# A change to a kernel

A Trainium2 kernel in raw Bass. Each change is traced through the code before it is run; then its result is given, and at the end why.

## The inputs

From the reference program:

~~~python
D_MODEL = 1024
BATCH = 1
SEQ = 512
DEPTH = 1
GRID_W = 64
CTX_LEN = 256
DA_HEADS = 4
DA_HEAD_DIM = 64
DA_V_DIM = 2 * DA_HEAD_DIM
DA_WIDTH = DA_HEADS * DA_V_DIM
HG_HEADS = 4
HG_HEAD_DIM = 128
HG_WIDTH = HG_HEADS * HG_HEAD_DIM
MIX_WIDTH = DA_WIDTH + HG_WIDTH
IN_WIDTH = 3 * DA_WIDTH + 5 * HG_WIDTH
SPLITS = (DA_WIDTH, 2 * DA_WIDTH, 3 * DA_WIDTH, 3 * DA_WIDTH + HG_WIDTH,
          3 * DA_WIDTH + 2 * HG_WIDTH, 3 * DA_WIDTH + 3 * HG_WIDTH, 3 * DA_WIDTH + 4 * HG_WIDTH)
CTX_KV_END = 3 * DA_WIDTH + 3 * HG_WIDTH
CTX_SPLITS = (DA_WIDTH, 2 * DA_WIDTH, 2 * DA_WIDTH + HG_WIDTH, 2 * DA_WIDTH + 2 * HG_WIDTH)
CHUNK = 64
Q_BLOCK = 128
N_EXPERTS = 16
CAPACITY_FACTOR = 2
EXPERT_FF = 1024
ROPE_THETA = 10000.0
NORM_EPS = 1e-6
N_MIXERS = 3
N_LAYERS_A = len(range(0, DEPTH, N_MIXERS))
N_LAYERS_B = len(range(1, DEPTH, N_MIXERS))
N_LAYERS_C = len(range(2, DEPTH, N_MIXERS))
RMS_EPS = 1e-6
D_FF = 4 * D_MODEL
CONV_W = 4
GDN_DK = 128
GDN_DV = 128
def setup_inputs(seed=0):
    out = dict(first_inputs(seed))
    for name, value in second_inputs(seed + 1).items():
        if name != "x":
            out[name + "_2"] = value
    return out
def setup_inputs(seed=0):
    import zlib
    import numpy as np
    out = dict(_drawn_inputs(seed))
    spreads = {}
    factors = {'norm_post_ffn': 3.047,
     'norm_mix_g_2': 3.326,
     'norm_mlp_g_2': 11.962,
     'gdn_o_norm_g_2': 18.12,
     'final_norm_g_2': 7.689}
    for name, (base, spread) in spreads.items():
        noise = np.random.default_rng([zlib.crc32(name.encode()), seed]).standard_normal(out[name].shape)
        drawn = base * np.exp(spread * noise) if base else spread * noise
        out[name] = jnp.asarray(drawn.astype(out[name].dtype))
    for name, factor in factors.items():
        out[name] = (out[name] * factor).astype(out[name].dtype)
    return out
~~~

## The kernel

This version passes the check below. Parts that the changes do not touch are left out, as marked.

~~~python
import math
import numpy as np
import concourse.bass as bass
import concourse.mybir as mybir
F32 = mybir.dt.float32
F32R = mybir.dt.float32r
U8 = mybir.dt.uint8
ALU = mybir.AluOpType
ACT = mybir.ActivationFunctionType
AX = mybir.AxisListType
P = 128
D = 1024
KD = D // P
T = 512
TC = 256
TT = T // P
CT = TC // P
TA = T + TC
AT = TA // P
COLS = 512
GRID_W = 64
HEADS = 4
# ... lines 23 to 26 left out
CAP = 2 * T // EXPERTS
FF = 1024
D_FF = 4096
GH = 8
CONV_W = 4
LEVELS = [1, 2, 4, 8, 16, 32, 64]
KB = 1024
V_C, V_CCTX, V_PREMIX, V_PREFFN, V_MIX2, V_MLP2, V_BADA, V_LB = 0, 8, 16, 24, 32, 40, 48, 96
V_ROWS = 112
# ... lines 36 to 39 left out
def shape_constants():
    i = np.arange(P)
    ident = np.eye(P, dtype=np.float32)
# ... lines 43 to 49 left out
    after = (i[:, None] > i[None, :]).astype(np.float32)
    half = HD // 2
# ... lines 52 to 54 left out
    ang_c = (t % GRID_W).astype(np.float32)[:, None] * inv_freq
    ang = np.concatenate([ang_r, ang_r, ang_c, ang_c] * 2, axis=-1).T.astype(np.float32)
    slot = np.broadcast_to(np.arange(1, CAP + 1, dtype=np.float32), (P, CAP))
    slot_col = (i % CAP + 1).astype(np.float32)[:, None]
    table = np.concatenate([ident, rot, upto, after, np.cos(ang), np.sin(ang), slot, slot_col], axis=1)
    masks = []
    for L in LEVELS:
        b = i // L
        masks.append((b[:, None] % 2 == 0) & (b[None, :] == b[:, None] + 1))
    up = np.stack(masks, axis=1).astype(np.float32)
# ... lines 65 to 71 stand in the diff
TABLE = 4 * P + 2 * T + CAP + 1
def allocate(nc):
    base = (nc.sbuf_base + 31) // 32 * 32
    def place(name, shape, at, dtype=F32):
        return nc.alloc_sbuf_tensor_at(name, shape, dtype, offset=base + at)
    m = Shared()
    m.ring = place("ring", [P, RING, KD, COLS], 0)
    m.table = place("table", [P, TABLE], 64 * KB)
    m.ident = m.table[:, 0:P]
    m.rot = m.table[:, P:2 * P]
    m.upto = m.table[:, 2 * P:3 * P]
    m.after = m.table[:, 3 * P:4 * P]
    m.cos = m.table[:, 4 * P:4 * P + T]
    m.sin = m.table[:, 4 * P + T:4 * P + 2 * T]
# ... lines 86 to 93 stand in the diff
    at += 256
    m.a1 = place("a1", [P, KD, 2], at)
    m.a2 = place("a2", [P, KD], at + 64)
    m.ones = place("ones", [P, P], at + 96)
    at += 96 + 512
    m.silu_c = place("silu_c", [P, KD, 32], at)
    at += KD * 32 * 4
    gates = at
    m.gate1 = place("gate1", [P, D], at)
    m.gate2 = place("gate2", [P, D], at + 4 * KB)
# ... lines 104 to 109 left out
    def arena(name, shape, kb, dtype=F32):
        size = int(np.prod(shape[1:])) * (1 if dtype == U8 else 4)
        assert kb * KB + size <= 122 * KB + 0, name
        return place(name, shape, work + int(kb * KB), dtype)
    def scratch(name, shape, kb, dtype=F32):
        return place(name, shape, kb * KB, dtype)
    def small(name, shape, at, dtype=F32):
        return place(name, shape, gates + at, dtype)
    m.arena, m.scratch, m.small = arena, scratch, small
    m.bank = nc.alloc_psum_tensor("bank", [P, 8, COLS], F32)
    return m
def slab_source(I, s):
    def cut(w, n, r=0):
        return w[r * D:(r + 1) * D, n * COLS:(n + 1) * COLS].rearrange("(k p) n -> p k n", p=P)
# ... lines 124 to 151 left out
def stream(eng, m, I, first, last, freed=None):
# ... lines 153 to 168 left out
        mm = pe.matmul(out, x, y, start=(start and i == 0), stop=(stop and i == 2))
    return mm
def chain(eng, sem):
    count = [0]
    def link(ins):
        count[0] += 1
        ins.then_inc(sem, 1)
# ... lines 176 to 184 left out
def add_bias(dve, m, src, half):
    b = m.vecs[:, V_BADA + 24 * half:V_BADA + 24 * half + 16].unsqueeze(2).to_broadcast([P, 16, 2])
    return dve.tensor_tensor(m.mod[:, 16 * half:16 * half + 16, :], src.rearrange("p (n s) -> p n s", s=2), b, ALU.add)
def modulation(nc, m, I):
    rows = m.arena("vec_rows", [V_ROWS, P], 72)
# ... lines 190 to 196 stand in the diff
    ss = m.arena("ss1", [P, AT], 86)
    sd = m.arena("sd1", [P, AT], 86.125)
    rstd = m.arena("rstd1", [P, AT], 86.25)
    bank = m.bank
# ... lines 201 to 204 left out
    staged = m.arena("ada_rows1", [P, COLS], 73.5)
# ... lines 206 to 216 left out
    with nc.Block() as block:
        @block.sync
        def _(sp):
            spans = [("c", V_C), ("norm_pre_mix", V_PREMIX), ("norm_pre_ffn", V_PREFFN),
                     ("norm_mix_g_2", V_MIX2), ("norm_mlp_g_2", V_MLP2), ("b_ada", V_BADA)]
            for name, at in spans:
                src = I[name].rearrange("o (k p) -> (o k) p", p=P)
                sp.dma_start(rows[at:at + src.shape[0], :], src).then_inc(rows_in, 16)
            sp.dma_start(rows[V_CCTX:V_CCTX + KD, :], I["c_ctx"].rearrange("(k p) -> k p", p=P)).then_inc(rows_in, 16)
            sp.dma_start(rows[V_LB:V_ROWS, :], I["hg_lower_bound"].rearrange("l d (h p) -> (l d h) p", p=P)).then_inc(rows_in, 16)
            sp.dma_start(conv_rows[:, :], I["gdn_conv_w_2"][0].rearrange("j (k p) -> (j k) p", p=P)).then_inc(rows_in, 16)
            sp.dma_start(m.table[:, :], I["k_table"]).then_inc(table_in, 16)
            sp.dma_start(x[:, 0:CT, :], I["ctx"][0].rearrange("(t p) d -> p t d", p=P)).then_inc(x_in[0], 16)
            sp.dma_start(x[:, CT:AT, :], I["x"][0].rearrange("(t p) d -> p t d", p=P)).then_inc(x_in[1], 16)
            stream(sp, m, I, 0, 4)
            sp.dma_start(wide_masks[:, :, :], I["k_masks"].rearrange("p (n q) -> p n q", q=P)).then_inc(masks_in, 16)
            stream(sp, m, I, S_IN, S_IN + 2, lambda s: (ada_done, s + 1))
        @block.gpsimd
        def _(pool):
            pool.memset(sc[:, :, :], 0.0).then_inc(silu_zero, 1)
            pool.memset(m.eps[:, :], EPS).then_inc(consts_set, 1)
            pool.memset(m.ones[:, :], 1.0).then_inc(consts_set, 1)
# ... lines 239 to 241 left out
        def _(pe):
# ... lines 243 to 245 left out
            pe.transpose(bank[:, 0, V_CONV:V_ALL], conv_rows[:, :], m.ident[0:CONV_W * 24, 0:CONV_W * 24]).then_inc(vecs_turned, 1)
# ... lines 247 to 258 left out
        def _(act):
            act.wait_ge(vecs_ready, 1)
            act.activation(sig[:, :], m.vecs[:, V_C:V_C + 16], ACT.Sigmoid).then_inc(sig_ready, 1)
            for t in range(AT):
                act.wait_ge(x_in[0 if t < CT else 1], 16)
# ... lines 264 to 266 left out
            act.wait_ge(squares, AT)
            act.wait_ge(consts_set, 2)
            act.activation(sd[:, :], ss[:, :], ACT.Sqrt, bias=m.eps[:, :], scale=1.0 / D).then_inc(roots, 1)
# ... lines 270 to 291 left out
def hidden_transposed(nc, m, I):
    bank, hT, xn = m.bank, m.hT, m.xn1
# ... lines 294 to 296 left out
    with nc.Block() as block:
# ... lines 298 to 315 left out
        def _(act):
            for k in range(KD):
                act.wait_ge(turned, k + 1)
                act.activation(hT[:, k, 0:TC], bank[:, 2 * (k % 4) + 1, 0:TC], ACT.Identity,
                               scale=m.a1[:, k, 1:2], bias=m.mod[:, k, 1:2]).then_inc(ctx_out, 1)
def project_in(nc, m, I):
    bank = m.bank
# ... lines 323 to 325 left out
    NB = len(bufs)
    units = []
    quarters = []
    for s, (name, major, ctx) in enumerate((("qT", 1, 0), ("kT", 1, 1), ("v", 0, 1), ("zf", 1, 1), ("zb", 1, 1),
                                            ("hv", 0, 1), ("hqT", 1, 0), ("hg", 0, 0))):
        dst = m.proj[name]
# ... lines 332 to 346 left out
    product = m.sem("in_product")
# ... lines 348 to 355 left out
    with nc.Block() as block:
# ... lines 357 to 404 left out
        def _(dve):
            def rest(q):
# ... lines 407 to 423 left out
    bank, q, k = m.bank, m.proj["qT"], m.proj["kT"]
# ... lines 425 to 481 left out
def attention(nc, m, I):
    bank, q, k, v, out = m.bank, m.proj["qT"], m.proj["kT"], m.proj["v"], m.mix_da
# ... lines 484 to 504 left out
    with nc.Block() as block:
# ... lines 506 to 535 left out
        def _(act):
# ... lines 537 to 543 left out
            for n in range(-1, N + 2):
                if n + 1 < N:
                    exp_of(n + 1, 0)
                if 0 <= n < N:
# ... lines 548 to 550 left out
                    act.activation(a2[:, :], e[:, n % 2, 1, :], ACT.Copy, scale=rl[:, n, 1:2]).then_inc(second_ready, 1)
                if n + 1 < N:
                    exp_of(n + 1, 1)
                if n >= 2:
# ... lines 555 to 557 left out
                    act.activation(out[:, t, h * P:(h + 1) * P], bank[:, 6 + w % 2, 0:P], ACT.Copy).then_inc(pv_out, 1)
                if 1 <= n <= N:
                    w = n - 1
                    act.wait_ge(turned, w + 1)
                    act.activation(aT[:, w % 2, :].rearrange("p (a n) -> p a n", a=2), bank[:, 4:6, 0:HALF],
                                   ACT.Copy).then_inc(diffT_ready, 1)
        @block.vector
        def _(dve):
# ... lines 566 to 570 left out
            for n in range(-1, N):
# ... lines 572 to 580 left out
                if n >= 0:
# ... lines 582 to 584 left out
                    dve.scalar_tensor_tensor(out=a[:, n % 2, :], in0=e[:, n % 2, 0, :], scalar=ri[:, n, 0:1], in1=a2[:, :],
                                             op0=ALU.mult, op1=ALU.add).then_inc(diff_ready, 1)
def forget_gates(nc, m, I):
    z = (m.proj["zf"], m.proj["zb"])
    diff = m.arena("lb_diff", [P, 8], 0)
    lb = m.arena("lb", [P, 8], 0.125)
    rest = m.arena("lb_rest", [P, 8], 0.25)
# ... lines 592 to 597 stand in the diff
    gp = m.arena("gate_norm", [P, 2, D], 14)
    gates_in = m.sem("gates_in")
    rest_done = m.rest_done
    sel_ready, rows_out, rest_out = m.sem("row_select_ready"), m.sem("ada_rows_out2"), m.sem("ada_rest_out")
    rest_step = m.sem("rest_step")
    bank = m.bank
    with nc.Block() as block:
# ... lines 605 to 611 left out
        def _(pe):
# ... lines 613 to 620 left out
            for n in range(16):
                g = 2 + n // 4
                mm = pe.matmul(bank[:, 6, 2 * n:2 * n + 2], staged[:, g // 4, (n % 4) * P:(n % 4 + 1) * P],
                               m.ident[:, 32 * (g % 4):32 * (g % 4) + 2], start=True, stop=True)
            mm.then_inc(rest_out, 1)
        @block.scalar
        def _(act):
            act.wait_ge(diff_ready, 1)
# ... lines 629 to 634 stand in the diff
            dve.tensor_tensor(diff[:, :], m.vecs[:, V_LB:V_LB + 8], m.vecs[:, V_LB + 8:V_LB + 16], ALU.subtract).then_inc(diff_ready, 1)
            dve.wait_ge(sig_ready, 1)
            dve.tensor_scalar(rest[:, :], lb[:, :], -1.0, 1.0, ALU.mult, ALU.add).then_inc(lb_step, 1)
            dve.wait_ge(lb_step, 1)
            for d in range(2):
# ... lines 640 to 646 stand in the diff
            dve.tensor_tensor(staged[:, :, :], m.rest_first[:, :, :], bank[:, 0:2, :], ALU.add).then_inc(rows_out, 1)
            dve.wait_ge(rest_out, 1)
            for half, (gate, b) in enumerate(((m.gate1, 2), (m.gate2, 4))):
                link(dve.tensor_tensor(gate[:, :], bank[:, b:b + 2, :].rearrange("p a n -> p (a n)"), gb[:, half, :], ALU.add))
                dve.tensor_tensor(gate[:, :], gate[:, :], gp[:, half, :], ALU.mult)
            dve.wait_ge(rest_out, 2)
# ... lines 653 to 807 stand in the diff
    ss = m.arena("mix_ss", [P, 2, nu], 120.5)
    sd = m.arena("mix_sd", [P, 2, nu], 120.75)
    rstd = m.arena("mix_rstd", [P, 2, nu], 121)
# ... lines 811 to 821 left out
    def wide(v):
        return v.unsqueeze(2).to_broadcast([P, nu, P])
    with nc.Block() as block:
        @block.sync
        def _(sp):
            sp.dma_start(w[:, 0, :], I["da_subln"].partition_broadcast(P)).then_inc(w_in, 16)
            sp.dma_start(w[:, 1, :], I["hg_norm"].partition_broadcast(P)).then_inc(w_in, 16)
            sp.wait_ge(w_in, 32)
# ... lines 830 to 841 stand in the diff
            act.activation(sq[:, 0], da[:, :, :], ACT.Square).then_inc(squared, 1)
            act.activation(sg[:, :, :], hg[:, :, :], ACT.Sigmoid).then_inc(silu_ready, 1)
            act.wait_ge(o_ready, 1)
            act.activation(sq[:, 1], bank[:, 0:TT, :], ACT.Square).then_inc(squared, 1)
            act.wait_ge(summed, 2)
            act.activation(sd[:, :, :], ss[:, :, :], ACT.Sqrt, bias=m.eps[:, :], scale=1.0 / P).then_inc(rooted, 1)
# ... lines 848 to 852 left out
        def _(dve):
# ... lines 854 to 856 left out
            for i in range(2):
                dve.wait_ge(squared, i + 1)
                dve.tensor_reduce(ss[:, i, :], heads(sq[:, i]), AX.X, ALU.add).then_inc(summed, 1)
# ... lines 860 to 867 left out
def turn_features(nc, m, tag, sources, dst, scale=None, shift=None, loads=None):
    bank = m.bank
    turned = m.sem(f"{tag}_turned")
    out = [m.sem(f"{tag}_out{i}") for i in range(2)]
    with nc.Block() as block:
# ... lines 873 to 883 left out
        def _(act):
            for k in range(0, KD, 2):
                act.wait_ge(turned, k + 1)
                if scale is None:
                    act.activation(dst[:, k, :], bank[:, k, :], ACT.Copy).then_inc(out[0], 1)
                elif shift is None:
                    act.activation(dst[:, k, :], bank[:, k, :], ACT.Copy, scale=scale[:, k:k + 1]).then_inc(out[0], 1)
                else:
                    act.activation(dst[:, k, :], bank[:, k, :], ACT.Identity, scale=scale[:, k:k + 1],
                                   bias=shift[:, k:k + 1]).then_inc(out[0], 1)
        @block.vector
        def _(dve):
            for k in range(1, KD, 2):
                dve.wait_ge(turned, k + 1)
                if scale is None:
                    dve.tensor_copy(dst[:, k, :], bank[:, k, :]).then_inc(out[1], 1)
                elif shift is None:
                    dve.tensor_scalar(dst[:, k, :], bank[:, k, :], scale[:, k:k + 1], None, ALU.mult).then_inc(out[1], 1)
                else:
                    dve.tensor_scalar(dst[:, k, :], bank[:, k, :], scale[:, k:k + 1], shift[:, k:k + 1],
                                      ALU.mult, ALU.add).then_inc(out[1], 1)
def rows_of(t, k):
    return [t[:, i, k * P:(k + 1) * P] for i in range(TT)]
def turn_mix(nc, m, I):
    turn_features(nc, m, "mixT", [rows_of(m.mix_da, k) for k in range(4)] + [rows_of(m.proj["hg"], k) for k in range(4)], m.mixT)
def residual(nc, m, I, tag, x, xn, products, loads, x_in=None, gate=None, part=None):
    bank = m.bank
    junk = m.arena(f"{tag}_square", [P, 2, D], 16)
    st = m.arena(f"{tag}_stats", [P, 6, TT], 121.5)
    add = m.arena(f"{tag}_add", [P, 2, D], 24)
    def name(n):
        return m.sem(f"{tag}_{n}")
# ... lines 916 to 918 left out
    def total(t):
        return bank[:, 2 * t:2 * t + 2, :].rearrange("p a n -> p (a n)") if part is None else part[:, t, :]
    with nc.Block() as block:
# ... lines 922 to 928 left out
        def _(act):
            def norm(t, src, row, squares, roots):
                act.activation(junk[:, t % 2, :], src, ACT.Square, accum_out=st[:, row, t:t + 1]).then_inc(squares, 1)
                act.wait_ge(squares, t + 1)
                act.activation(st[:, row + 1, t:t + 1], st[:, row, t:t + 1], ACT.Sqrt, bias=m.eps[:, :],
                               scale=1.0 / D).then_inc(roots, 1)
# ... lines 935 to 944 left out
        def _(dve):
# ... lines 946 to 958 left out
            for t in range(TT):
                src = total(t)
# ... lines 961 to 963 left out
                if gate is not None:
# ... lines 965 to 970 left out
                    src = add[:, t % 2, :]
# ... lines 972 to 975 left out
def project_out(nc, m, I):
# ... lines 977 to 991 left out
def turn_ffn(nc, m, I):
    turn_features(nc, m, "h2T", [rows_of(m.xn2, k) for k in range(KD)], m.h2T, m.a2[:, :], m.mod[:, 16:24, 0],
                  loads=lambda sp: stream(sp, m, I, S_EXP, S_EXP + SLOTS))
def route(nc, m, I):
    bank = m.bank
    E = EXPERTS
# ... lines 998 to 1002 left out
    left = m.arena("aff_left", [E, T], 90)
    chosen = m.arena("chosen", [E, T], 92)
    place = m.arena("place", [E, T], 83)
    ones = m.arena("ones_row", [E, T], 85)
# ... lines 1007 to 1058 left out
def experts(nc, m, I):
    bank = m.bank
    H = CAP
# ... lines 1062 to 1086 left out
    at = {slab: S_EXP + n for n, slab in enumerate(EXPERT_SLABS)}
# ... lines 1088 to 1091 left out
    with nc.Block() as block:
# ... lines 1093 to 1173 left out
        def _(act):
            def take_in(i):
                act.wait_ge(gathered, i + 1)
                for k in range(4):
                    ins = act.activation(xin[:, k, :], bank[:, 0, k * P:(k + 1) * P], ACT.Identity,
                                         scale=m.a2[:, k:k + 1], bias=m.mod[:, 16 + k, 0:1])
# ... lines 1180 to 1209 left out
        def _(dve):
# ... lines 1211 to 1217 left out
            def take_in(i):
                dve.wait_ge(gathered, i + 1)
                for k in range(4, KD):
                    ins = dve.tensor_scalar(xin[:, k, :], bank[:, 1, (k - 4) * P:(k - 3) * P], m.a2[:, k:k + 1],
# ... lines 1222 to 1237 left out
            for e in range(EXPERTS + 1):
# ... lines 1239 to 1251 left out
                if e:
                    i, r = divmod(e - 1, 2)
                    for half in range(2):
                        dst = slice(r * H, (r + 1) * H), slice(half * COLS, (half + 1) * COLS)
# ... lines 1256 to 1271 left out
def gdn_project(nc, m, I):
    bank = m.bank
# ... lines 1274 to 1276 left out
    NB = len(bufs)
# ... lines 1278 to 1292 left out
    with nc.Block() as block:
# ... lines 1294 to 1299 left out
        def _(pe):
            def both(k, cols):
# ... lines 1302 to 1334 left out
        def _(dve):
            def rest(q):
# ... lines 1337 to 1402 left out
def gdn_norms(nc, m, I):
    bank = m.bank
    NQ = 2 * GH
    order = list(range(GH, 2 * GH)) + list(range(GH))
    sq = m.arena("gdn_square", [P, 4, T], 112)
# ... lines 1408 to 1421 left out
    v_turned, k_turned = m.sem("gdn_v_turned"), m.sem("gdn_k_turned")
# ... lines 1423 to 1531 left out
def gdn_pairs(nc, m, I):
    bank = m.bank
    NB = TT * 2
# ... lines 1535 to 1546 left out
    with nc.Block() as block:
        @block.gpsimd
        def _(pool):
            for n in range(-1, NB):
                b = n + 1
                if b < NB:
# ... lines 1553 to 1558 left out
                    pool.tensor_tensor(m.negA[:, b], m.after.unsqueeze(1).to_broadcast([P, 4, P]),
                                       m.neg_beta[:, c, hs].unsqueeze(2).to_broadcast([P, 4, P]), ALU.mult).then_inc(nb_ready, 1)
# ... lines 1561 to 1566 left out
                pool.tensor_tensor(m.qkT[:, b], m.qkT[:, b], m.upto.unsqueeze(1).to_broadcast([P, 4, P]), ALU.mult).then_inc(masked, 1)
                rows = m.vtok[:, c, hh * COLS:(hh + 1) * COLS]
# ... lines 1569 to 1609 left out
def gdn_inverse(nc, m, I):
    bank = m.bank
    B = P // 2
# ... lines 1613 to 1615 left out
    NB = TT * 2
    X = m.arena("inv_X", [P, 2, 4 * B], 112)
    masks = m.arena("inv_masks", [P, len(LEVELS), 2, B], 114, U8)
    ident = m.arena("inv_ident", [P, B], 115)
    pair = m.scratch("inv_pair", [P, NB, 2, 4, B], 16)
    last = len(LEVELS) - 1
    rounds = [(l, b) for l in range(last + 1) for b in range(NB)]
    masks_set, ident_set, pair_set = m.sem("inv_masks_set"), m.sem("inv_ident_set"), m.sem("inv_pair_set")
# ... lines 1624 to 1626 left out
    def half(d):
        return slice(d * B, (d + 1) * B)
    def head(h):
        return slice(h * B, (h + 1) * B)
    with nc.Block() as block:
        @block.sync
        def _(sp):
            sp.dma_start(w[:, :], I["gdn_o_norm_g_2"].partition_broadcast(P)).then_inc(w_in, 16)
        @block.gpsimd
# ... lines 1636 to 1642 stand in the diff
            pool.wait_ge(w_in, 16)
            for t in range(TT):
                pool.wait_ge(sig, t + 1)
# ... lines 1646 to 1648 left out
                pool.tensor_tensor(heads, heads, w[:, :].unsqueeze(1).to_broadcast([P, GH, P]), ALU.mult)
# ... lines 1650 to 1697 left out
        def _(act):
            act.wait_ge(ident_set, 1)
            act.activation(pair[:, NB // 2:, :, :, :].rearrange("p b s h c -> p (b s h) c"),
                           ident[:, :].unsqueeze(1).to_broadcast([P, 4 * NB, B]), ACT.Copy).then_inc(pair_set, 1)
            for n in range(len(rounds) - NB):
                l, b = rounds[n + NB]
                rows = slice(0, P if l < last else B)
# ... lines 1705 to 1707 left out
                act.activation(X[rows, n % 2, :], bank[rows, n % 2, 0:4 * B], ACT.Copy).then_inc(x_out, 1)
# ... lines 1709 to 1734 left out
def gdn_scan(nc, m, I):
    bank = m.bank
    NB = TT * 2
    S = m.arena("gdn_state", [P, 2, COLS], 112)
# ... lines 1739 to 1743 left out
    def cut(h):
        return slice(h * P, (h + 1) * P)
    with nc.Block() as block:
# ... lines 1747 to 1783 left out
        def _(act):
            for c in range(TT):
# ... lines 1786 to 1791 left out
                for g in range(2 if c else 0):
# ... lines 1793 to 1795 left out
                    for h in range(4):
                        ins = act.activation(oi[:, g, cut(h)], bank[:, 2 + g, cut(h)], ACT.Copy,
                                             scale=m.decays[:, 0, c, 4 * g + h:4 * g + h + 1])
                    ins.then_inc(oi_ready, 1)
        @block.vector
        def _(dve):
            for c in range(TT):
                for g in range(2 if c else 0):
                    dve.wait_ge(ks_ready, 2 * (c - 1) + g + 1)
                    for h in range(4):
                        v = m.vtok[:, c, cut(4 * g + h)]
                        ins = dve.scalar_tensor_tensor(out=v, in0=bank[:, g, cut(h)],
# ... lines 1808 to 1817 left out
                for g in range(2):
# ... lines 1819 to 1822 left out
                    elif c < TT - 1:
                        dve.wait_ge(qs_ready, n - 1)
                        dve.wait_ge(s_ready, n - 1)
                        for h in range(4):
                            ins = dve.scalar_tensor_tensor(out=S[:, g, cut(h)], in0=S[:, g, cut(h)],
# ... lines 1828 to 1839 left out
def gdn_gate(nc, m, I):
    o, gate = m.vtok, m.gate
    sq = m.arena("gdn_o_square", [P, TT, D], 16)
# ... lines 1843 to 1897 left out
def mlp(nc, m, I, out):
    bank, x = m.bank, m.x
    GROUPS = D_FF // D
    h_parts = (m.arena("h4T_hi", [P, KD, T], 16, F32R), m.arena("h4T_lo", [P, KD, T], 48, F32R))
    up = (m.arena("up_hi", [P, KD, T], 64, F32R), m.arena("up_lo", [P, KD, T], 80, F32R))
    bufs = split_buffers(m, "mlp_w", (0, 8, 96, 104))
    NB = len(bufs)
    r = m.arena("mlp_relu", [P, 2, T], 112)
    sq = m.arena("mlp_relu2", [P, 2, T], 116)
# ... lines 1907 to 1921 left out
        return sum(n is None for _, _, _, n in quarters[:q])
    with nc.Block() as block:
# ... lines 1924 to 1956 left out
        def _(act):
# ... lines 1958 to 1980 left out
            for t in range(TT):
# ... lines 1982 to 1988 left out
                act.activation(st[:, 1, t:t + 1], st[:, 0, t:t + 1], ACT.Sqrt, bias=m.eps[:, :], scale=1.0 / D).then_inc(roots, 1)
        @block.gpsimd
        def _(pool):
            for u in range(GROUPS * KD):
# ... lines 1993 to 1995 left out
                pool.tensor_tensor(sq[:, u % 2, :], r[:, u % 2, :], r[:, u % 2, :], ALU.mult).then_inc(squared, 1)
        @block.vector
        def _(dve):
            def rest(q):
# ... lines 2000 to 2002 left out
                dve.tensor_tensor(lo, slab_part(m, s, i, n is not None), hi, ALU.subtract).then_inc(w_lo, 1)
            rest(0)
            for k in range(KD):
                dve.wait_ge(h_hi, k + 1)
                dve.tensor_tensor(h_parts[1][:, k, :], m.h4T[:, k, :], h_parts[0][:, k, :], ALU.subtract).then_inc(h_lo, 1)
            for q in range(1, NB):
                rest(q)
            for q, (s, i, g, n) in enumerate(quarters):
                if n is None:
                    u = ups(q)
                    dve.wait_ge(up_hi, u + 1)
                    dve.tensor_tensor(up[1][:, u % KD, :], sq[:, u % 2, :], up[0][:, u % KD, :], ALU.subtract).then_inc(up_lo, 1)
                elif i == 3:
                    dve.wait_ge(used, q + 1)
                    for t in range(TT):
                        o = x[:, t, n * COLS:(n + 1) * COLS]
                        dve.tensor_tensor(o, o, bank[:, 4 + t, :], ALU.add).then_inc(added, 1)
# ... lines 2020 to 2038 left out
        mm = pe.matmul(m.bank[q:q + 32, b + g // 4, :], m.silu_c[:, k, :], w[:, g * COLS:(g + 1) * COLS],
                       start=(k == first), stop=(k == last), skip_group_check=True)
# ... lines 2041 to 2048 left out
def build(nc, I, out, stop=None, dump=None):
    m = allocate(nc)
    m.slab_loaded = [nc.alloc_semaphore(f"slab_loaded{i}") for i in range(SLOTS)]
    m.slabs = [m.ring[:, i] for i in range(RING)] + [
        m.arena(f"expert_slab{i}", [P, KD, COLS], kb)[:, :, :] for i, kb in enumerate((0, 16, 106))]
    m.xn1 = m.arena("xn1", [P, AT, D], 24)
    m.hT = m.arena("hT", [P, KD, TA], 60)
    m.proj = {
        "qT": m.arena("qT", [P, HEADS, T], 0), "kT": m.arena("kT", [P, HEADS, TA], 8),
        "v": m.arena("v", [P, AT, COLS], 20), "zf": m.arena("zf", [P, HEADS, TA], 32),
        "zb": m.arena("zb", [P, HEADS, TA], 44), "hv": m.arena("hv", [P, AT, COLS], 56),
        "hqT": m.arena("hqT", [P, HEADS, T], 68), "hg": m.arena("hg", [P, TT, COLS], 76),
# ... lines 2061 to 2067 stand in the diff
    m.h2T = m.arena("h2T", [P, KD, T], 64)
    m.moe = m.arena("expert_sum", [P, TT, D], 64)
    m.y = (m.arena("expert_out_hi", [P, D], 80, F32R), m.arena("expert_out_lo", [P, D], 84, F32R))
# ... lines 2071 to 2076 left out
    NB = 2 * TT
# ... lines 2078 to 2097 left out
    def sem(name):
        held.append(nc.alloc_semaphore(name))
        return held[-1]
    m.sem = sem
    for stage in STAGES:
# ... lines 2103 to 2106 left out
            held.clear()
        if stop == stage.__name__:
            dump(nc, m)
# ... lines 2110 to 2116 stand in the diff
USED = ["x", "c", "ctx", "c_ctx", "w_ada", "b_ada", "norm_pre_mix", "norm_post_mix", "norm_pre_ffn", "norm_post_ffn",
        "w_in", "da_lambda_q1", "da_lambda_k1", "da_lambda_q2", "da_lambda_k2", "da_subln", "hg_lower_bound",
        "hg_norm", "w_out", "w_router", "w_gate", "w_up", "w_down", "norm_mix_g_2", "norm_mlp_g_2", "mlp_w1_2",
# ... lines 2120 to 2127 left out
    I = {name: nc.dram_tensor(name, a.shape, mybir.dt.from_np(a.dtype), kind="ExternalInput").ap()
         for name, a in arrays.items()}
# ... lines 2130 to 2133 left out
~~~

## The check

Each version is built for the chip and then run in the instruction-level simulator with its race detector on. The run must end, and the outputs must be finite and agree with the reference within bounds. A version can fail by a data race, a semaphore race, a deadlock, NaN or inf, wrong values, a read of memory that it has not written, or a refusal by the build. The simulator fills memory that was never written with NaN and refuses most reads of bytes that still belong to an earlier tile. The race detector takes semaphore waits and drains, with what follows from them, as order. Queue order serves between TensorE's matmuls and transposes, except in the row-tile case below; on another engine it does not order a compute instruction's write after an earlier compute instruction's read, whatever the distance. It also counts as data races, when nothing orders them, two engines on one PSUM bank and 32-partition quadrant, reads included; two matmuls from different row tiles of one tiling mode into one bank and quadrant; and two Pool instructions in which different Q7 cores both read or both write the same 16 partitions, the cores being counted from each operand's start partition. A wait on an engine's compute instruction covers its earlier compute instructions. Most reads of SBUF or PSUM bytes last written under another tensor's name are refused, padding included.

## Change 1, to the kernel above

~~~diff
--- before.py
+++ after.py
@@ -65,7 +65,7 @@
     low = np.stack([m.T for m in masks], axis=1).astype(np.float32)
     return {
         "k_table": np.ascontiguousarray(table.astype(np.float32)),
-        "k_masks": np.ascontiguousarray(np.concatenate([up, low], axis=1).reshape(P, -1)),
+        "k_masks": np.ascontiguousarray(np.concatenate([up, low, up + low], axis=1).reshape(P, -1)),
     }
 class Shared:
     pass
@@ -86,8 +86,8 @@
     m.slot = m.table[:, 4 * P + 2 * T:4 * P + 2 * T + CAP]
     m.slot_col = m.table[:, TABLE - 1:TABLE]
     at = 64 * KB + (TABLE * 4 + 31) // 32 * 32
-    m.masks = place("masks", [P, 2 * len(LEVELS), P], at, U8)
-    at += 2 * len(LEVELS) * P
+    m.masks = place("masks", [P, 3 * len(LEVELS), P], at, U8)
+    at += 3 * len(LEVELS) * P
     m.vecs = place("vecs", [P, V_ALL], at)
     at += V_ALL * 4
     m.mod = place("mod", [P, 32, 2], at)
@@ -190,7 +190,7 @@
     conv_rows = m.arena("conv_rows", [CONV_W * 24, P], 72.5)
     sig = m.arena("sig_c", [P, 16], 73)
     sc = m.silu_c
-    wide_masks = m.arena("wide_masks", [P, 2 * len(LEVELS), P], 88)
+    wide_masks = m.arena("wide_masks", [P, 3 * len(LEVELS), P], 88)
     x = m.arena("x_rows", [P, AT, D], 0)
     xn = m.xn1
     junk = m.arena("square1", [P, 2, D], 78)
@@ -592,6 +592,7 @@
     diff_ready = m.sem("lb_diff_ready")
     sig_ready = m.sem("forget_sig_ready")
     lb_step = m.sem("lb_step")
+    forget_ready = m.sem("forget_ready")
     staged = m.arena("ada_rows2", [P, 2, COLS], 2)
     sel = m.arena("row_select", [P, 4, P], 22)
     gb = m.arena("gate_bias", [P, 2, D], 6)
@@ -629,6 +630,9 @@
             act.activation(lb[:, :], diff[:, :], ACT.Sigmoid).then_inc(sig_ready, 1)
             for d in range(2):
                 act.activation(z[d][:, :, :], z[d][:, :, :], ACT.Sigmoid).then_inc(sig_ready, 1)
+            for d in range(2):
+                act.wait_ge(forget_ready, HEADS * (d + 1))
+                act.activation(m.kl[d][:, :, :], z[d][:, :, :], ACT.Identity, bias=m.ones[:, 0:1], scale=-1.0)
         @block.vector
         def _(dve):
             dve.tensor_copy(sel[:, :, :], m.ident.rearrange("p (g n) -> p g n", g=4)[:, :, 0:1].to_broadcast([P, 4, P])).then_inc(sel_ready, 1)
@@ -640,7 +644,8 @@
                 dve.wait_ge(sig_ready, 2 + d)
                 for h in range(HEADS):
                     n = HEADS * d + h
-                    dve.tensor_scalar(z[d][:, h, :], z[d][:, h, :], rest[:, n:n + 1], lb[:, n:n + 1], ALU.mult, ALU.add)
+                    dve.tensor_scalar(z[d][:, h, :], z[d][:, h, :], rest[:, n:n + 1], lb[:, n:n + 1], ALU.mult,
+                                      ALU.add).then_inc(forget_ready, 1)
             link = chain(dve, rest_step)
             dve.wait_ge(gates_in, 4 * 16)
             dve.wait_ge(rest_done, 2 * RING)
@@ -653,155 +658,166 @@
             link(add_bias(dve, m, bank[:, 6, 0:32], 1))
             dve.scalar_tensor_tensor(out=m.a2[:, :], in0=m.mod[:, 24:32, 0], scalar=1.0,
                                      in1=m.vecs[:, V_PREFFN:V_PREFFN + KD], op0=ALU.add, op1=ALU.mult)
-def recurrence(nc, m, I, d):
+def recurrence(nc, m, I):
     bank, q, hv = m.bank, m.proj["hqT"], m.proj["hv"]
-    reach, other = (m.proj["zf"], m.proj["zb"]) if d == 0 else (m.proj["zb"], m.proj["zf"])
-    k = m.arena(f"hk{d}", [P, HEADS, TA], 0)
-    left = m.arena(f"left{d}", [P, HEADS, TA], 12)
+    z = (m.proj["zf"], m.proj["zb"])
+    kl, qr, S = m.kl, m.qr, m.states
     scores = m.scores
-    X = m.arena(f"hX{d}", [P, 2, HEADS, T], 92)
-    ends = m.arena(f"ends{d}", [P, HEADS, AT], 118.5 + d * 0.25)
-    kT = m.arena(f"hkT{d}", [P, AT, COLS], 12)
-    S = m.states[d]
-    qh, kh = (1, 0) if d == 0 else (0, 1)
     nL = len(LEVELS)
-    diag = 1 if d == 0 else 0
-    rounds = diag + nL
-    order = [0, 1, 2, 3, 4] if d == 0 else [1, 0, 5, 4, 3]
+    H = HEADS
+    B = P // 2
+    both = m.arena("hkx", [P, H, T], 16)
+    spare = [m.scratch(f"hg_total{d}", [P, H * TA // 2], 52 + 6 * d) for d in range(2)]
+    kT = [m.arena(f"hkT{d}", [P, AT, COLS], 32 + 12 * d) for d in range(2)]
+    sides = ((1, 0), (0, 1))
+    orders = ([0, 1, 2, 3, 4], [1, 0, 5, 4, 3])
+    turns = [(d, c) for d in range(2) for c in orders[d]]
+    gains = [(d, j) for d in range(2) for j in range(len(orders[d]))]
+    def total(d, l):
+        src = spare[d] if l % 2 else z[d][:, :, :].rearrange("p h t -> p (h t)")
+        return src[:, 0:H * TA // LEVELS[l]] if l < nL else src[:, 0:H * AT]
     def halves(t, L):
         return t[:, :, :].rearrange("p h t -> p (h t)").rearrange("p (n two l) -> p n two l", two=2, l=L)
-    def lat_halves(t, L, at=0):
-        return t[:, :, at:at + T].rearrange("p h (n two l) -> p h n two l", two=2, l=L)
-    def total(t, L, half):
-        at = L - 1 if d == 0 else 0
-        v = halves(t, L)[:, :, half, at:at + 1]
-        return v.to_broadcast([P, v.shape[1], L])
-    def name(x):
-        return m.sem(f"{x}{d}")
-    k_ready, ones_set, diag_ready = name("hk_ready"), name("left_ones"), name("diag_ready")
-    q_side, k_side, product, read_out = name("q_side"), name("k_side"), name("h_product"), name("h_read_out")
-    left_grown, reach_grown, ends_kept = name("left_grown"), name("reach_grown"), name("ends_kept")
-    k_last, k_turned, kT_ready, q_last = name("k_last"), name("k_turned"), name("hkT_ready"), name("q_last")
-    gain, state = name("state_gain"), name("state_ready")
+    def lat_halves(t, L):
+        return t[:, :, :].rearrange("p h (n two l) -> p h n two l", two=2, l=L)
+    def cut(h):
+        return slice(h * P, (h + 1) * P)
+    both_ready, diag, diag_out, read_out = m.sem("hkx_ready"), m.sem("h_diag"), m.sem("h_diag_out"), m.sem("h_read_out")
+    q_side = [m.sem(f"q_side{d}") for d in range(2)]
+    k_side = [m.sem(f"k_side{d}") for d in range(2)]
+    product = [m.sem(f"h_product{d}") for d in range(2)]
+    total_ready = [m.sem(f"h_total{d}") for d in range(2)]
+    k_turned, kT_ready, gain = m.sem("hk_turned"), m.sem("hkT_ready"), m.sem("state_gain")
+    state = [m.sem(f"state_ready{d}") for d in range(2)]
     with nc.Block() as block:
         @block.gpsimd
         def _(pool):
-            pool.memset(left[:, :, :], 1.0).then_inc(ones_set, 1)
-            pool.wait_ge(ones_set, 1)
-            pool.wait_ge(k_ready, 1)
+            pool.tensor_tensor(qr[1][:, :, :], q[:, :, :], z[1][:, :, TC:TA], ALU.mult).then_inc(q_side[1], 1)
             for l, L in enumerate(LEVELS):
-                r = l + diag
-                if l >= 1:
-                    pool.wait_ge(left_grown, l)
-                if r >= 2:
-                    pool.wait_ge(product, r - 1)
-                x = X[:, r % 2].rearrange("p h (n two l) -> p h n two l", two=2, l=L)
-                for h in range(HEADS):
-                    ins = pool.tensor_tensor(x[:, h, :, kh, :], lat_halves(k, L, TC)[:, h, :, kh, :],
-                                             lat_halves(left, L, TC)[:, h, :, kh, :], ALU.mult)
-                ins.then_inc(k_side, 1)
-                pool.wait_ge(k_side, l + 1)
-                if l >= 1:
-                    pool.wait_ge(reach_grown, l)
-                pool.tensor_tensor(halves(left, L)[:, :, kh, :], halves(left, L)[:, :, kh, :],
-                                   total(reach, L, qh), ALU.mult).then_inc(left_grown, 1)
-            pool.wait_ge(left_grown, nL)
-            pool.tensor_tensor(k[:, :, :], k[:, :, :], left[:, :, :], ALU.mult).then_inc(k_last, 1)
+                for d in range(2):
+                    qh, kh = sides[d]
+                    pool.wait_ge(product[d], l + 1)
+                    if l:
+                        pool.wait_ge(total_ready[d], l)
+                        pool.wait_ge(k_side[d], l)
+                    rows = halves(kl[d], L)[:, :, kh, :]
+                    far = total(d, l).rearrange("p (n two) -> p n two", two=2)[:, :, qh:qh + 1]
+                    pool.tensor_tensor(rows, rows, far.to_broadcast([P, far.shape[1], L]), ALU.mult).then_inc(k_side[d], 1)
         @block.vector
         def _(dve):
-            dve.tensor_scalar(k[:, :, :], reach[:, :, :], -1.0, 1.0, ALU.mult, ALU.add).then_inc(k_ready, 1)
-            if diag:
-                dve.wait_ge(k_ready, 1)
-                dve.tensor_tensor(X[:, 0], k[:, :, TC:TA], other[:, :, TC:TA], ALU.subtract).then_inc(diag_ready, 1)
-                dve.wait_ge(diag_ready, 1)
-                dve.tensor_scalar(X[:, 0], X[:, 0], 1.0, None, ALU.add).then_inc(diag_ready, 1)
-            def read(r):
-                dve.wait_ge(product, r + 1)
-                if r >= 1:
-                    dve.wait_ge(read_out, r)
-                for h in range(HEADS):
-                    src = bank[:, 4 * (r % 2) + h, :].rearrange("p (c t) -> p c t", c=TT)
-                    dst = scores[:, h, :].rearrange("p (c t) -> p c t", c=TT)
-                    if r < diag:
-                        ins = dve.tensor_tensor(dst, src, m.ident.unsqueeze(1).to_broadcast([P, TT, P]), ALU.mult)
-                    else:
-                        mask = m.masks[:, nL * d + r - diag, :].unsqueeze(1).to_broadcast([P, TT, P])
-                        ins = dve.copy_predicated(dst, mask, src)
+            def grow_total(d, l):
+                src = total(d, l).rearrange("p (n two) -> p n two", two=2)
+                if l:
+                    dve.wait_ge(total_ready[d], l)
+                    dve.wait_ge(k_side[d], l)
+                    dve.wait_ge(q_side[d], l + 1)
+                dve.tensor_tensor(total(d, l + 1), src[:, :, 0], src[:, :, 1], ALU.mult).then_inc(total_ready[d], 1)
+            def grow_query(d, l, L):
+                qh, kh = sides[d]
+                dve.wait_ge(product[d], l + 1)
+                if l:
+                    dve.wait_ge(total_ready[d], l)
+                dve.wait_ge(q_side[d], l + 1)
+                rows = lat_halves(qr[d], L)[:, :, :, qh, :]
+                far = total(d, l).rearrange("p (h n two) -> p h n two", h=H, two=2)[:, :, TC // (2 * L):, kh:kh + 1]
+                dve.tensor_tensor(rows, rows, far.to_broadcast([P, H, far.shape[2], L]), ALU.mult).then_inc(q_side[d], 1)
+            def read(l):
+                if l == 0:
+                    dve.wait_ge(diag_out, H)
+                else:
+                    dve.wait_ge(read_out, l)
+                for d in range(2):
+                    dve.wait_ge(product[d], l + 1)
+                mask = m.masks[:, 2 * nL + l, :].unsqueeze(1).to_broadcast([P, TT, P])
+                for h in range(H):
+                    ins = dve.copy_predicated(scores[:, h, :].rearrange("p (c t) -> p c t", c=TT), mask,
+                                              bank[:, 4 * (l % 2) + h, :].rearrange("p (c t) -> p c t", c=TT))
                 ins.then_inc(read_out, 1)
+            dve.tensor_tensor(qr[0][:, :, :], q[:, :, :], z[0][:, :, TC:TA], ALU.mult).then_inc(q_side[0], 1)
+            dve.tensor_tensor(both[:, :, :], kl[0][:, :, TC:TA], kl[1][:, :, TC:TA], ALU.add).then_inc(both_ready, 1)
             for l, L in enumerate(LEVELS):
-                r = l + diag
-                if l >= 1:
-                    dve.wait_ge(reach_grown, l)
-                if r >= 2:
-                    dve.wait_ge(product, r - 1)
-                x = X[:, r % 2].rearrange("p h (n two l) -> p h n two l", two=2, l=L)
-                dve.tensor_tensor(x[:, :, :, qh, :], lat_halves(q, L)[:, :, :, qh, :],
-                                  lat_halves(reach, L, TC)[:, :, :, qh, :], ALU.mult).then_inc(q_side, 1)
-                if r >= 1:
-                    read(r - 1)
-                dve.wait_ge(left_grown, l + 1)
-                dve.wait_ge(q_side, l + 1)
-                dve.tensor_tensor(halves(reach, L)[:, :, qh, :], halves(reach, L)[:, :, qh, :],
-                                  total(reach, L, kh), ALU.mult).then_inc(reach_grown, 1)
-            read(rounds - 1)
-            dve.wait_ge(reach_grown, nL)
-            at = P - 1 if d == 0 else 0
-            dve.tensor_copy(ends[:, :, :], reach[:, :, :].rearrange("p h (c t) -> p h c t", t=P)[:, :, :, at]).then_inc(ends_kept, 1)
-            dve.wait_ge(ends_kept, 1)
-            dve.tensor_tensor(reach[:, :, TC:TA], reach[:, :, TC:TA], q[:, :, :], ALU.mult).then_inc(q_last, 1)
-            for j, c in enumerate(order):
-                dve.wait_ge(gain, j + 1)
+                for d in range(2):
+                    grow_total(d, l)
+                for d in range(2):
+                    grow_query(d, l, L)
+                read(l)
+            for n, (d, j) in enumerate(gains):
+                dve.wait_ge(gain, n + 1)
+                b = (6 + n) % 8
                 if j == 0:
-                    dve.tensor_copy(S[:, 0], bank[:, j, :]).then_inc(state, 1)
+                    dve.tensor_copy(S[d][:, 0], bank[:, b, :]).then_inc(state[d], 1)
                     continue
-                dve.wait_ge(state, j)
-                for h in range(HEADS):
-                    cut = slice(h * P, (h + 1) * P)
-                    ins = dve.scalar_tensor_tensor(out=S[:, j, cut], in0=S[:, j - 1, cut], scalar=ends[:, h, c:c + 1],
-                                                   in1=bank[:, j, cut], op0=ALU.mult, op1=ALU.add)
-                ins.then_inc(state, 1)
+                if j == 1:
+                    dve.wait_ge(total_ready[d], nL)
+                dve.wait_ge(state[d], j)
+                for h in range(H):
+                    at = h * AT + orders[d][j]
+                    ins = dve.scalar_tensor_tensor(out=S[d][:, j, cut(h)], in0=S[d][:, j - 1, cut(h)], scalar=total(d, nL)[:, at:at + 1],
+                                                   in1=bank[:, b, cut(h)], op0=ALU.mult, op1=ALU.add)
+                ins.then_inc(state[d], 1)
         @block.tensor
         def _(pe):
-            for r in range(rounds):
-                if r < diag:
-                    pe.wait_ge(diag_ready, 2)
-                else:
-                    pe.wait_ge(q_side, r - diag + 1)
-                    pe.wait_ge(k_side, r - diag + 1)
-                if r >= 2:
-                    pe.wait_ge(read_out, r - 1)
-                for h in range(HEADS):
-                    for c in range(TT):
-                        cut = slice(c * P, (c + 1) * P)
-                        x = X[:, r % 2, h, cut]
-                        mm = pe.matmul(bank[:, 4 * (r % 2) + h, cut], x, q[:, h, cut] if r < diag else x,
-                                       start=True, stop=True)
-                mm.then_inc(product, 1)
-            pe.wait_ge(k_last, 1)
-            pe.wait_ge(read_out, rounds)
-            for c in range(AT):
-                for h in range(HEADS):
-                    mm = pe.transpose(bank[:, c, h * P:(h + 1) * P], k[:, h, c * P:(c + 1) * P], m.ident)
+            for l, L in enumerate(LEVELS):
+                for d in range(2):
+                    qh, kh = sides[d]
+                    pe.wait_ge(q_side[d], l + 1)
+                    if l:
+                        pe.wait_ge(k_side[d], l)
+                    if l == 1:
+                        pe.wait_ge(diag_out, H)
+                    elif l:
+                        pe.wait_ge(read_out, l - 1)
+                    for h in range(H):
+                        b = 4 * (l % 2) + h
+                        for c in range(TT):
+                            if L < B:
+                                for i in range(2):
+                                    at = c * P + i * B
+                                    mm = pe.matmul(bank[i * B:(i + 1) * B, b, at:at + B].rearrange("p (n two l) -> p n two l", two=2, l=L)[:, :, qh, :],
+                                                   kl[d][:, h, TC + at:TC + at + B],
+                                                   qr[d][:, h, at:at + B].rearrange("p (n two l) -> p n two l", two=2, l=L)[:, :, qh, :],
+                                                   start=True, stop=True)
+                            else:
+                                t, s = c * P + qh * B, c * P + kh * B
+                                mm = pe.matmul(bank[kh * B:(kh + 1) * B, b, t:t + B], kl[d][:, h, TC + s:TC + s + B],
+                                               qr[d][:, h, t:t + B], start=True, stop=True)
+                    mm.then_inc(product[d], 1)
+                if l == 0:
+                    pe.wait_ge(both_ready, 1)
+                    for h in range(H):
+                        for c in range(TT):
+                            mm = pe.matmul(bank[:, 4 + h, cut(c)], both[:, h, cut(c)], q[:, h, cut(c)], start=True, stop=True)
+                        mm.then_inc(diag, 1)
+            for g, (d, c) in enumerate(turns):
+                pe.wait_ge(k_side[d], nL)
+                pe.wait_ge(read_out, nL - 1 if g < 4 else nL)
+                if g >= 8:
+                    pe.wait_ge(kT_ready, g - 7)
+                for h in range(H):
+                    mm = pe.transpose(bank[:, (4 + g) % 8, cut(h)], kl[d][:, h, cut(c)], m.ident)
                 mm.then_inc(k_turned, 1)
-            for j, c in enumerate(order):
-                pe.wait_ge(kT_ready, AT)
-                for h in range(HEADS):
-                    cut = slice(h * P, (h + 1) * P)
-                    mm = pe.matmul(bank[:, j, cut], kT[:, c, cut], hv[:, c, cut], start=True, stop=True)
+            for n, (d, j) in enumerate(gains):
+                pe.wait_ge(kT_ready, max(5 * (d + 1), min(n + 3, len(turns))))
+                if n >= 8:
+                    pe.wait_ge(state[0], n - 7)
+                c = orders[d][j]
+                for h in range(H):
+                    mm = pe.matmul(bank[:, (6 + n) % 8, cut(h)], kT[d][:, c, cut(h)], hv[:, c, cut(h)], start=True, stop=True)
                 mm.then_inc(gain, 1)
         @block.scalar
         def _(act):
-            for c in range(AT):
-                act.wait_ge(k_turned, c + 1)
-                act.activation(kT[:, c, :], bank[:, c, :], ACT.Copy).then_inc(kT_ready, 1)
-def recurrence_forward(nc, m, I):
-    recurrence(nc, m, I, 0)
-def recurrence_backward(nc, m, I):
-    recurrence(nc, m, I, 1)
+            for h in range(H):
+                act.wait_ge(diag, h + 1)
+                act.activation(scores[:, h, :], bank[:, 4 + h, :], ACT.Copy).then_inc(diag_out, 1)
+            for g, (d, c) in enumerate(turns):
+                act.wait_ge(k_turned, g + 1)
+                act.wait_ge(q_side[d], nL + 1)
+                act.wait_ge(total_ready[d], nL)
+                act.activation(kT[d][:, c, :], bank[:, (4 + g) % 8, :], ACT.Copy).then_inc(kT_ready, 1)
 def mix_outputs(nc, m, I):
     bank, hv, hg, da = m.bank, m.proj["hv"], m.proj["hg"], m.mix_da
     nu = TT * HEADS
-    sq = m.arena("mix_square", [P, 2, TT, COLS], 0)
+    sq = m.arena("mix_square", [P, 2, TT, COLS], 92)
     sg = m.arena("mix_sig", [P, TT, COLS], 16)
     o = m.arena("mix_o", [P, TT, COLS], 24)
     w = m.arena("mix_norm_w", [P, 2, P], 119.5)
@@ -830,12 +846,12 @@
         @block.tensor
         def _(pe):
             for c in range(TT):
-                lat = slice(TC + c * P, TC + (c + 1) * P)
+                lat = slice(c * P, (c + 1) * P)
                 for h in range(HEADS):
                     cut = slice(h * P, (h + 1) * P)
-                    pe.matmul(bank[:, c, cut], m.scores[:, h, c * P:(c + 1) * P], hv[:, CT + c, cut], start=True, stop=False)
-                    pe.matmul(bank[:, c, cut], m.proj["zf"][:, h, lat], m.states[0][:, 1 + c, cut], start=False, stop=False)
-                    mm = pe.matmul(bank[:, c, cut], m.proj["zb"][:, h, lat], m.states[1][:, 1 + TT - 1 - c, cut], start=False, stop=True)
+                    pe.matmul(bank[:, c, cut], m.scores[:, h, lat], hv[:, CT + c, cut], start=True, stop=False)
+                    pe.matmul(bank[:, c, cut], m.qr[0][:, h, lat], m.states[0][:, 1 + c, cut], start=False, stop=False)
+                    mm = pe.matmul(bank[:, c, cut], m.qr[1][:, h, lat], m.states[1][:, 1 + TT - 1 - c, cut], start=False, stop=True)
             mm.then_inc(o_ready, 1)
         @block.scalar
         def _(act):
@@ -1636,7 +1652,7 @@
         def _(pool):
             for d in range(2):
                 pool.tensor_copy(masks[half(d), :, :, :].rearrange("p l s c -> p s l c"),
-                                 m.masks[half(d), :, half(d)].rearrange("p (s l) c -> p s l c", s=2)).then_inc(masks_set, 1)
+                                 m.masks[half(d), 0:2 * len(LEVELS), half(d)].rearrange("p (s l) c -> p s l c", s=2)).then_inc(masks_set, 1)
             pool.wait_ge(masks_set, 2)
             pool.memset(m.invT[:, :, :, 0:B], 0.0).then_inc(zero_set, 1)
             pool.wait_ge(zero_set, 1)
@@ -2061,7 +2077,9 @@
     }
     m.mix_da = m.arena("mix_da", [P, TT, COLS], 84)
     m.scores = m.arena("scores", [P, HEADS, T], 24)
-    m.states = (m.arena("states0", [P, 5, COLS], 108), m.arena("states1", [P, 5, COLS], 92))
+    m.states = (m.scratch("states0", [P, 5, COLS], 32), m.scratch("states1", [P, 5, COLS], 42))
+    m.kl = (m.arena("hk0", [P, HEADS, TA], 92), m.arena("hk1", [P, HEADS, TA], 104))
+    m.qr = (m.arena("hqr0", [P, HEADS, T], 0), m.arena("hqr1", [P, HEADS, T], 8))
     m.mixT = m.arena("mixT", [P, KD, T], 0)
     m.x = m.arena("x", [P, TT, D], 32)
     m.xn2 = m.arena("xn2", [P, TT, D], 48)
@@ -2110,7 +2128,7 @@
             return
     mlp(nc, m, I, out)
 STAGES = [modulation, hidden_transposed, project_in, rotary, attention, forget_gates,
-          recurrence_forward, recurrence_backward, mix_outputs, turn_mix, project_out, turn_ffn, route,
+          recurrence, mix_outputs, turn_mix, project_out, turn_ffn, route,
           experts, scatter, turn_gdn, gdn_project, gdn_norms, gdn_pairs, gdn_inverse, gdn_scan, gdn_gate,
           turn_gdn_out, gdn_project_out, turn_mlp]
 RELEASE = (mix_outputs, scatter, gdn_pairs)
~~~

### Trace

1. Hunks in order.
 - `k_masks` gains `up + low`: 21 masks of 128 columns.
 - `m.masks` grows from 14 to 21 × 128 U8, so 896 bytes more; everything after it shifts.
 - `wide_masks` arena at 88 grows to 21·128·4 = 10752 bytes.
 - `forget_gates`: semaphore `forget_ready`; ScalarE writes `m.kl[d]` = 1 − z; VectorE increments after each of 8 gates.
 - `recurrence`: both directions in one stage, using `kl`, `qr`, `states`, `both`, `spare`, `kT`, `scores`, all 8 banks.
 - `mix_square` moves from 0 to 92; the PE reads `m.qr` instead of z.
 - `gdn_inverse` slices masks `0:14`.
 - `states` move to scratch 32 and 42; `kl` at arena 92 and 104; `qr` at arena 0 and 8.
 - STAGES loses one entry.

2. Masks. `up` is [P,7,P] and `low` likewise; both are float32 after the astype, so the sum is 0/1, since up and low of one level are disjoint. `2 * nL + l` runs 14 to 20, inside 21. The DMA view `(n q)` with q=128 gives n=21. `wide_masks` spans 88 to 98.5 KiB, within 122. The lines that cast it to `m.masks` are left out; they were written for whole tensors or for an index range, which is not printed. `gdn_inverse` has `s=2` over 14, giving l=7, consistent. Arena growth is 896 bytes, and the limit for the whole allocation cannot be formed from the printed lines.

3. Arena map in recurrence. qr0 0–8, qr1 8–16, both 16–24, scores 24–32, zf 32–44, zb 44–56, hv 56–68, hqT 68–76, hg 76–84, mix_da 84–92, kl0 92–104, kl1 104–116. kT0 32–44 and kT1 44–56 lie over z. Scratch: states0 32–42, states1 42–52, totals 52–58 and 58–64 (H·TA//2 = 1536 floats = 6 KiB). The ring is 64 KiB, so these fit below 64 if the ring slots there are idle. Is the ring being loaded in this stage? Previously recurrence had no sync block, and neither does this one. `forget_gates` waits `rest_done, 2 * RING`, so its `w_ada` slabs are done; whether later slabs have been streamed by then rests on the left-out `stream` and sync lines. `project_out` needs w_out slabs; do their loads sit in `mix_outputs`' sync block, after `w_in`? states are read by the PE in `mix_outputs`: do any loads to slots 2 and 3 there wait for `o_ready`? RING = 4 at 16 KiB each (64 KiB); slots 2 and 3 hold states at 32–52. The lines after `sp.wait_ge(w_in, 32)`, 830 to 832 or so, are printed. They are not in the diff's changes. Hunk context begins at line 830 with `@block.tensor`, directly after `sp.wait_ge(w_in, 32)`, so the sync program ends there. No ring load is there. `RELEASE` contains `mix_outputs`.

4. kl in `forget_gates`. Written at arena 92–116. Other arena tensors there: diff, lb, rest at 0–0.5, staged 2, gate_bias 6–14, gate_norm 14–22, sel 22–24. `m.rest_first` placement is left out. Before, X sat at 92–108 and ends at 118.5 in the stage after, so 92–108 is shown free only from then; states0 at 108–118 likewise. Whether `rest_first` lives in 92–116 during `forget_gates` cannot be read. ScalarE waits `forget_ready >= 4` for d=0 and 8 for d=1; VectorE increments in order, so the counts mean the whole z[d]. VectorE's read of z and write in place are the same instruction. `m.ones[:, 0:1]` is a [P,1] fp32 bias. ScalarE's z Sigmoid precedes the VectorE write through `sig_ready`. Identity gives 1 − z. Legal.

5. Block end orders stages, as the earlier code relied on. Does a Block end cover kl's final ScalarE write, which increments nothing? The old unlinked `tensor_scalar` on z and the last `m.a2` write also carried no increment and were read by the following stages, and those passed. The race detector counts drains as order.

6. GpSimd first: qr1 = q·z1[TC:TA], incrementing q_side[1]; VectorE: qr0, and both = kl0+kl1. qr overlaps lb/staged/gate_bias of the finished stage. PE l=0: d=0 waits q_side[0]≥1, d=1 q_side[1]≥1. L=1<64: outputs are [64 partitions, 64 columns] viewed `(n two l)` with two sliced: shape [64, 32, 1]. lhsT is kl [128, 64] so M=64, K=128; output partition start 0 or 64, legal as column tiles. rhs [128,32,1]. Column tiles at 0 and 64 have the same row tile (K=128 full), so no row-tile clash.

7. PSUM coverage. At level l, direction 0 writes columns with qh=1 and direction 1 the columns with qh=0, so all 64 columns of each 64-row half-block are written: block-diagonal halves. `read(l)` with the mask up+low copies cells with adjacent sibling blocks. `copy_predicated` reads all 128×128 of each bank, including the off-diagonal halves of 64×64, rows 0–63 at columns 64–127. For l=0 these cells of banks 0–3 are not written by the level-0 matmuls. Were they written under the tensor "bank" earlier? bank is one tensor kept through the kernel; attention, rotary and project_in fill banks 0–3 on 128 partitions with wide outputs, so data is finite there and masked out. Level 6 (L=64): d=0: qh=1, kh=0: rows 0–63, columns 64–127; d=1: rows 64–127, columns 0–63; the mask needs those. Banks at l=6: 0–3. Good.

8. Is the mask direction right? scores is [s, t]; up: s block even and t block = s+1, forward direction d=0, qh=1, kh=0: row s in even block, column t in odd. In the level write d=0 fills columns in odd blocks for all s, masked to sibling even. Correct. The diagonal is (kl0+kl1)·q over matching index: the old d=0 diag was X = k − other + 1 = (1−z0)+(1−z1). Equal to both. The full `both`×q product is copied to scores by ScalarE with no identity mask. Do all off-diagonal cells get overwritten? Every pair s≠t in one 128 block differs at one highest bit, so one level covers it. The seven levels cover everything. Good.

9. Query and key scaling. Level l: query needs the product of gates from the block's start to t. qr starts q·z(t), the reach of length 1. After level l, the qh rows multiply by the total of sibling kh at length L. In `grow_query` far is `total(d,l)` at kh, from index TC//(2L) of n: the TC offset is whole. For total layout (h n two), n per head = TA/(2L) = 6 at L=64, and TC/(2L)=2, leaving 4. Good. Keys start 1−z and multiply kh rows by the total of qh: for d=0, even rows by the odd total, product over s+1 to block end. Good. The product at level l uses values before the growth, which `product[d] >= l+1` enforces.

10. Totals: total(d,0) = z itself; total 1 goes to spare, total 2 to z, alternating. `total(d,l+1)` write hazards: l=1 writes z[d], whose total-0 readers are grow_total l=0 (total_ready≥1), GpSimd at l=0 (k_side≥1), grow_query l=0 (q_side≥2), and the initial qr (q_side≥1). grow_total waits total_ready≥l, k_side≥l and q_side≥l+1. l=1: 1, 1 and 2. Closed. In l=0, total 1 goes to spare with no readers before. At l=6, total 7 → nL odd, spare, `src[:, 0:H*AT]` = 24 floats. total(d,6) is 3072/64 = 48 in z. spare max use is 1536. The l=0 initial `both` and qr0 reads by VectorE of z are followed by a write only after waits. Overlap at `total(d,2)` in z also needs qr1's initial GpSimd read: q_side[1] covers it.

11. q_side[1] is incremented by GpSimd once and then VectorE: grow_query waits `q_side[d] >= l+1` before its own increment, so no mixed meeting. For l=0, the wait ≥1 is met only by the GpSimd write. state, total_ready: single engines.

12. Bank hazards. Level l uses banks 4(l%2)+h; `both` uses 4–7 after level 0. At l=1 the PE waits diag_out ≥4 so ScalarE's reads are over. VectorE read(0) is of banks 0–3 with product≥1 for both. At l≥2 it waits read_out≥l−1. read(0) waits diag_out 4 before writing scores. Consecutive `copy_predicated` write scores in place: read(l) waits read_out ≥ l. Deadlock: grow_total(l) waits k_side≥l, GpSimd at l−1 needs product≥l; PE at l needs read_out≥l−1, emitted in VectorE iteration l−2... grow_query(l) waits product l+1, and PE l waits read_out≥l−1 from read(l−2). Fine.

13. Transposes. g=0..9, bank (4+g)%8. g<4 uses banks 4–7, last used by level 5, read(5) → read_out 6 = nL−1. Good; g = 4 to 7 banks 0–3, read_out 7. g≥8 waits kT_ready≥g−7. kT write on z needs the totals' readers done: total(d,6) in z is read by GpSimd l=6 (k_side 7 → k_turned, since PE waits it), grow_query 6 (q_side 8 = nL+1) and grow_total 6 (total_ready 7). Closed.

14. Gains: n, bank (6+n)%8. kT_ready for d=0: max(5, n+3): n=0 bank 6 held g=2 (read at kT_ready 3) and no later g (g=10). n=2 bank 0: g=4, needs 5. n=4: bank 2, g=6 needs 7 = n+3. n=6: bank 4, g=0 and 8; wait 10. n=8, bank 6: state[0]≥1. n=9: bank 7, state[0]≥2. Good. States: j uses S[d][:, j−1], wait state[d]≥j. kT_ready order indexes 5 per direction. Scalar `total(d,7)` at h·AT+c matches (h n). Masks: `ends` matched whole-128 decays. The contexts: states index 1+c for d=0 as before.

15. `mix_outputs`: sq at 92–108 (16 KiB) over kl, dead. `mix_ss` at 120.5. w at 119.5. It reads qr at 0–16, and sg at 16–24, o at 24–32 share scores: `o` was at 24 before too. After, mixT at 0 follows as before. `m.qr` arena 0 against `sq` formerly there is why it moved.

16. New-name reads: kT1 [P,6,COLS] reads order c of orders only, all written. `kl` full TA transposed only for used c. `states` in scratch: written before read. z after kT: not read again. GpSimd `total` operand broadcast with step fits; Q7 cores keep to their own partitions, all starting at 0. GpSimd in-place l and l+1 wait k_side. The builder's view merges `h t` on slices: full tensors, contiguous. `lat_halves(qr)` is `h (n two l)`: `p h n l`, 4 dims with P; `rows` has P,H,n,L = three free dims plus stride; far.to_broadcast the same. At L=64 n=4, fine.

17. Forecast: the riskiest new access is the reuse of z as kT, closed by `act.wait_ge(total_ready[d], nL)` with q_side and k_side. What stays open is left-out placement: ring slots 2 and 3 idle, `rest_first`, and total space. No printed line fails, so a pass is the likeliest outcome.

Verdict before the run: it passes the check (chance of passing: 73 in 100).

### Result

The version failed with a data race.

~~~text
RaceCondition: Single-core race (core 0)
WRITE(hk0_79) without proper synchronization with prior op READ(hk0_79) which is DVE instruction #236, but this WRITE is only synchronized with DVE instructions through #235.
Prior Instruction I-3103 : DVE TensorTensor out=[dt.float32@hkx_3039_set:[[2048, 128], [1, 2048]]] in=[dt.float32@hk0_79_set+256:[[3072, 128], [768, 4], [1, 512]], dt.float32@hk1_80_set+256:[[3072, 128], [768, 4], [1, 512]]] op=AluOpType.add  update:S[hkx_ready]++1
Current Instruction I-3049 :  PL TensorTensor wait:S[h_product0]>=1 out=[dt.float32@hk0_79_set:[[3072, 128], [2, 1536]]] in=[dt.float32@hk0_79_set:[[3072, 128], [2, 1536]], dt.float32@zf_70_set+1:[[3072, 128], [2, 1536]]] op=AluOpType.mult  update:S[k_side0]++1
~~~

## Trying a fix

The message pairs VectorE #236 (I-3103), the add that reads `kl[0]` and `kl[1]` into `both`, with GpSimd I-3049, which at level 0 multiplies the even columns of `hk0` in place. Before that write GpSimd waits only for `product[0]` at 1. The PE reaches that count after `q_side[0]` at 1, the increment of VectorE's earlier qr0 product, so VectorE is covered through #235 only. `both_ready` is waited for by the PE after both level-0 increments, so it protects `both` but not its inputs. The in-place key growth set this off. GpSimd must wait for `both_ready` before its first write of either key tensor. The same slip stands for `kl[1]`, which `both` also reads. One wait in front of the level loop serves both directions and all levels, and leaves VectorE and the PE unchanged.

~~~diff
--- before.py
+++ after.py
@@ -694,4 +694,5 @@
         def _(pool):
             pool.tensor_tensor(qr[1][:, :, :], q[:, :, :], z[1][:, :, TC:TA], ALU.mult).then_inc(q_side[1], 1)
+            pool.wait_ge(both_ready, 1)
             for l, L in enumerate(LEVELS):
                 for d in range(2):
~~~

VectorE's add carries the only increment of `both_ready` and has no wait before it, so the new wait cannot deadlock; it orders the reads of `kl[0]` and `kl[1]` before every GpSimd write. No memory is added. Recounting the totals, banks, transposes and gains finds their other reuses ordered. The remaining risk is a fault hidden behind this first one, likeliest in ring space or placements that rest on left-out lines. Chance of passing: 86 in 100.

The patched version passed the check.

The run confirms that one GpSimd wait on `both_ready` cures the fault, and shows no second one behind it; the patched version was not run on a chip. It gives up only overlap of the first key growth with VectorE's add. Issuing that add ahead of the `qr[0]` multiply would, by the code, let `q_side[0]` cover it, but no run tested that. Neither direction's need for the wait was tested alone.

## Why change 1 failed

The rule is the check's: a write must be ordered after an earlier read by another engine, through semaphore waits or drains and what follows from them. Before the change, GpSimd wrote the keys only in the last multiply, after `pool.wait_ge(left_grown, nL)`. The loop before it had waited on `reach_grown`, which VectorE raises after its reads of `k`, so those waits covered them.

On a chip the engines are independent, and the Trainium skill's overview calls unsynchronised access a real hazard. Its SBUF page says a two-input VectorE instruction holds the shared read interface, blocking a GpSimd reader, which may often hide the overlap. Whether values would change is not run and not settled.

The trace in hindsight. Step 10 went wrong. It says "The l=0 initial `both` and qr0 reads by VectorE of z are followed by a write only after waits." The `both` add reads `kl[0]` and `kl[1]`, not z, so its true operands were never set against the writer of `kl`. Step 9's sentence on `product[d] >= l+1` is true of the matmul, but the matmul is the only reader it set against the key growth, and step 16 checked only successive GpSimd writes through `k_side`.

The printed code showed the gap: the add has its own semaphore, and in the failing version no GpSimd line waits on it. Step 17 named the reuse of z as `kT` as the riskiest new access, and so weighed the wrong tensor; the patched version passed with that reuse unchanged. Its sentence "No printed line fails" was false, since the unordered write and read are both printed.

To carry over. When a change makes one engine write a tensor, in place or not, list every earlier reader of those bytes on other engines and trace the writer's order, by waits or drains, back to each; a semaphore raised by the instruction just before a read does not cover that read.
